# A change to a kernel

A Trainium2 kernel in Tile for eight cores. Each change is traced through the code before it is run; then its result is given, and at the end why.

## The inputs

From the reference program:

~~~python
D_MODEL = 2048
BATCH = 1
SEQ = 128
DEPTH = 1
DEC_BATCH = 1
DEC_SEQ = 512
PAST_LEN = 128
GRID_W = 64
N_HEADS = 8
QK_NOPE_DIM = 128
ROPE_DIM = 64
V_DIM = 128
KV_RANK = 256
ATTN_W = N_HEADS * V_DIM
CONV_W = D_MODEL - ATTN_W
CONV_K = 3
Q_COLS = N_HEADS * (QK_NOPE_DIM + ROPE_DIM)
IN_COLS = Q_COLS + KV_RANK + ROPE_DIM + 3 * CONV_W
D_FF = -(-8 * D_MODEL // (3 * 256)) * 256
Q_BLOCK = 128
ROPE_THETA = 10000.0
EPS = 1e-6
kernel_name = "hybrid_mla_shortconv_diffusion_step"
_drawn_inputs = setup_float32
def setup_float32(seed: int = 0) -> dict:
    key = jax.random.key(0)
    ks = jax.random.split(key, 24)
    f32 = jnp.float32
    def nrm(k, shape, s=1.0):
        return jax.random.normal(k, shape, f32) * s
    def gain(k, shape):
        return 1.0 + 0.05 * jax.random.normal(k, shape, f32)
    return {
        'x_prompt': nrm(ks[0], (BATCH, SEQ, D_MODEL)),
        'x_sample': nrm(ks[1], (DEC_BATCH, DEC_SEQ, D_MODEL)),
        'cache_ckv': nrm(ks[2], (DEC_BATCH, DEPTH, PAST_LEN, KV_RANK)),
        'cache_krope': nrm(ks[3], (DEC_BATCH, DEPTH, PAST_LEN, ROPE_DIM)),
        'c': nrm(ks[4], (DEC_BATCH, D_MODEL)),
        'c_ctx': nrm(ks[5], (D_MODEL,)),
        'w_ada': nrm(ks[6], (DEPTH, D_MODEL, 6 * D_MODEL), 0.5 * D_MODEL ** -0.5),
        'b_ada': nrm(ks[7], (DEPTH, 6 * D_MODEL), 0.02),
        'g_norm1': gain(ks[8], (DEPTH, D_MODEL)),
        'w_in': nrm(ks[9], (DEPTH, D_MODEL, IN_COLS), D_MODEL ** -0.5),
        'g_kv': gain(ks[10], (DEPTH, KV_RANK)),
        'w_uk': nrm(ks[11], (DEPTH, KV_RANK, N_HEADS, QK_NOPE_DIM), KV_RANK ** -0.5),
        'w_uv': nrm(ks[12], (DEPTH, KV_RANK, N_HEADS, V_DIM), KV_RANK ** -0.5),
        'w_conv': nrm(ks[13], (DEPTH, CONV_K, CONV_W), CONV_K ** -0.5),
        'g_attn_out': gain(ks[14], (DEPTH, ATTN_W)),
        'g_conv_out': gain(ks[15], (DEPTH, CONV_W)),
        'w_out': nrm(ks[16], (DEPTH, D_MODEL, D_MODEL), D_MODEL ** -0.5),
        'g_norm2': gain(ks[17], (DEPTH, D_MODEL)),
        'w_gate_up': nrm(ks[18], (DEPTH, D_MODEL, 2 * D_FF), D_MODEL ** -0.5),
        'w_down': nrm(ks[19], (DEPTH, D_FF, D_MODEL), D_FF ** -0.5),
        'g_final': gain(ks[20], (D_MODEL,)),
    }
def setup_float32(seed=0):
    import zlib
    import numpy as np
    out = dict(_drawn_inputs(seed))
    spreads = {}
    factors = {'cache_krope': 3.351, 'g_attn_out': 5.654, 'g_conv_out': 5.62, 'g_norm2': 4.099}
    for name, (base, spread) in spreads.items():
        noise = np.random.default_rng([zlib.crc32(name.encode()), seed]).standard_normal(out[name].shape)
        drawn = base * np.exp(spread * noise) if base else spread * noise
        out[name] = __import__('jax').numpy.asarray(drawn.astype(out[name].dtype))
    for name, factor in factors.items():
        out[name] = (out[name] * factor).astype(out[name].dtype)
    return out
def setup_inputs():
    return {k: jnp.asarray(v).astype(jnp.bfloat16) for k, v in setup_float32(0).items()}
~~~

## The kernel

This version passes the check below. Parts that the changes do not touch are left out, as marked.

~~~python
import numpy as np
import ml_dtypes
from concourse import mybir
import concourse.bass as bass
BF = mybir.dt.bfloat16
F32 = mybir.dt.float32
AF = mybir.ActivationFunctionType
ALU = mybir.AluOpType
AX = mybir.AxisListType
EPS = 1e-6
ALL8 = ("core_a", "core_b", "hbm")
GROUPS = [list(range(8))]
SCALE = float((128 + 64) ** -0.5)
def input_shard_spec():
    return {
        "x_sample": (None, ALL8, None),
        "x_prompt": (None, ALL8, None),
        "g_norm1": (None, ALL8),
        "g_norm2": (None, ALL8),
        "g_attn_out": (None, ALL8),
        "g_conv_out": (None, ALL8),
        "w_conv": (None, None, ALL8),
# ... lines 23 to 27 left out
def _constants():
    bf = ml_dtypes.bfloat16
    ident = np.eye(128, dtype=np.float32)
# ... lines 31 to 47 left out
    cols = np.tile(np.arange(64, dtype=np.float32), 8)
# ... lines 49 to 57 left out
def kernel(tc, ins, outs):
    nc = tc.nc
    PE, ACT, DVE, PL, SP = nc.tensor, nc.scalar, nc.vector, nc.gpsimd, nc.sync
# ... lines 61 to 63 left out
    def dep(inst, after):
        tc.add_manual_dep(inst.ins, after.ins.name,
                          mybir.DependencyInfo(mybir.DependencyClass.Sync, mybir.DependencyReason.DATA),
                          reason="pace")
    with tc.sbuf_pool(name="sb", bufs=1) as pool, \
# ... lines 69 to 71 left out
        def at(name, shape, dt, off):
            return pool.tile(shape, dt, name=name, offset=off)
        def nbytes(shape, dt):
            n = 1
            for s in shape[1:]:
                n *= s
            n *= 4 if dt == F32 else 2
            return (n + 63) // 64 * 64
        class Region:
            def __init__(self, size):
                self.base = top[0]
                self.size = size
                top[0] += size
                self.cur = 0
            def reset(self):
                self.cur = 0
            def __call__(self, name, shape, dt):
                t = at(name, shape, dt, self.base + self.cur)
                self.cur += nbytes(shape, dt)
                assert self.cur <= self.size, (name, self.cur, self.size)
                return t
        def big():
            return psb.tile([128, 1024], F32, name="big")
        def small(shape, dt):
            return pss.tile(shape, dt, name="small")
        R1 = Region(47104)
        R1b = Region(32768)
        R2 = Region(46 * 1024)
        RM = Region(20480)
        RY = Region(20608)
        RP = Region(212800 - top[0])
        cb = RP("cb", [128, 624], BF)
        ident = cb[:, 0:128]
# ... lines 105 to 112 left out
        vecT = RP("vecT", [128, 21], F32)
# ... lines 114 to 118 left out
        modT = RP("modT", [128, 3, 2, 2], F32)
# ... lines 120 to 128 left out
        X2o = RP("X2o", [128, 5, 256], BF)
        Rn = RP("Rn", [128, 640], F32)
        rowc = RP("rowc", [1, 640], BF)
        rowa = RP("rowa", [1, 640], BF)
        rowy = RP("rowy", [1, 640], BF)
        rg_c = RP("rg_c", [8, 640], BF)
        rg_a = RP("rg_a", [8, 640], BF)
        rg_y = RP("rg_y", [8, 640], BF)
        crow = RP("crow", [32, 128], BF)
        cg = RP("cg", [128, 8, 2, 80], BF)
        yl = [RP(f"yl{m}", [128, 642], BF) for m in range(2)]
        sqt = RP("sqt", [128, 640], BF)
# ... lines 141 to 148 left out
        wq = R1("wq", [128, 16, 256], BF)
        adaX = [ada1[0], ada1[1], at("ada_2", [128, 16, 256], BF, R1.base + 24576), at("ada_5", [128, 16, 256], BF, R1.base + 24576 + 10240)]
        ckT = at("ckT", [128, 2, 640], BF, R1.base + 16384 + 4096)
        hown = R1("hown", [128, 16, 80], BF)
        wcv = [R1b(f"wcv{i}", [128, 16, 128], BF) for i in range(3)]
        hg = [R1b(f"hg{i}", [128, 8, 4, 80], BF) for i in range(4)]
        mc = RM("mc", [128, 8, 640], BF)
        ma = RM("ma", [128, 8, 640], BF)
# ... lines 157 to 171 left out
        V = R2("V", [128, 6, 128], BF)
# ... lines 173 to 175 left out
        P = [R2(f"P{i}", [128, 640], BF) for i in range(5)]
        PT = R2("PT", [128, 5, 512], BF)
        PTp = R2("PTp", [128, 128], BF)
        xTo = R2("xTo", [128, 16, 80], BF)
        oa = R2("oa", [128, 640], BF)
        cvr = R2("cvr", [128, 640], BF)
        cvs = R2("cvs", [128, 640], BF)
# ... lines 183 to 201 left out
        PL.memset(zp[:, 642:643], 0.0)
        def ada_src(a, k0, k1):
            return ins["w_ada"][0, k0 * 128:k1 * 128, bass.ds(pid * 256 + a * 2048, 256)].rearrange("(k p) n -> p k n", p=128)
        GN1, BAD, GN2, GAT, GCV, WCV = 0, 2, 14, 16, 17, 18
        for a in (1, 0):
            for h in range(2):
                SP.dma_start(out=ada1[a][:, 8 * h:8 * h + 8, :], in_=ada_src(a, 8 * h, 8 * h + 8))
            if a == 1:
                SP.dma_start(out=rowsA[0:2, :], in_=ins["g_norm1"][0].rearrange("(m p) -> m p", p=128))
                b6 = ins["b_ada"][0].rearrange("(a q) -> a q", a=6)
                for m in range(2):
                    SP.dma_start(out=rowsA[2 + 6 * m:8 + 6 * m, :], in_=b6[:, bass.ds(pid * 256 + m * 128, 128)])
        def w_in_src(c0, n, dyn, k0=0, k1=16):
            c = bass.ds(pid * dyn + c0, n) if dyn else slice(c0, c0 + n)
            return ins["w_in"][0, k0 * 128:k1 * 128, c].rearrange("(k p) n -> p k n", p=128)
        def ld_wq(h):
            return SP.dma_start(out=wq[:, 8 * h:8 * h + 8, :], in_=w_in_src(0, 256, 192, 8 * h, 8 * h + 8))
        ld_wq(0)
        def rsq(dst, src, tmp):
            n = src.shape[0]
            ACT.activation(tmp, src, AF.Ln, bias=eps_t[0:n, :])
            ACT.activation(dst, tmp, AF.Exp, scale=-0.5)
        def warm(n, cols=512):
            pw = small([128, 512], F32)
            for _ in range(n):
                PE.matmul(pw[:, 0:cols], lhsT=ident, rhs=cb[:, 0:cols], start=True, stop=True)
        ACT.activation(xhat[:], x_own[:], AF.Square, scale=float(2048 ** -0.5), accum_out=st[0:80, 0:1])
        rsq(st[0:80, 1:2], st[0:80, 0:1], st[0:80, 1:2])
        for h in range(2):
            px = small([128, 8, 80], BF)
            for k in range(8):
                PE.transpose(px[:, k, :], x_own[:, (8 * h + k) * 128:(8 * h + k + 1) * 128], ident[0:80, 0:80])
            DVE.tensor_copy(xTo[:, 8 * h:8 * h + 8, :], px[:])
        pt = small([128, 32], BF)
        PE.transpose(pt[:], crow[:], ident[0:32, 0:32])
        ACT.activation(sgc[:], pt[:], AF.Exp, scale=-1.0)
        DVE.tensor_scalar(xhat[:], x_own[:], st[0:80, 1:2], None, ALU.mult)
        DVE.tensor_scalar(sgc[:], sgc[:], 1.0, None, ALU.add)
        DVE.reciprocal(sgc[:], sgc[:])
        DVE.tensor_tensor(cT[:].rearrange("p g k -> p (g k)"), pt[:], sgc[:], ALU.mult)
        ACT.dma_start(out=rowsB[0:2, :], in_=ins["g_norm2"][0].rearrange("(m p) -> m p", p=128))
        ACT.dma_start(out=rowsB[2:3, :], in_=ins["g_attn_out"][:, :])
        ACT.dma_start(out=rowsB[3:4, :], in_=ins["g_conv_out"][:, :])
        ACT.dma_start(out=rowsB[4:7, :], in_=ins["w_conv"][0])
        warm(5)
        pm = big()
        pmv = pm[:].rearrange("p (m x) -> p m x", m=2)
        def ada_mm(a, h):
            for m in range(2):
                for k in range(8 * h, 8 * h + 8):
                    PE.matmul(pmv[:, m, 2 * a:2 * a + 2], lhsT=ada1[a][:, k, m * 128:(m + 1) * 128], rhs=cT[:, :, k],
                              start=(k == 0), stop=(k == 15))
        for h in range(2):
            px = small([128, 8, 80], BF)
            for k in range(8):
                PE.transpose(px[:, k, :], xhat[:, (8 * h + k) * 128:(8 * h + k + 1) * 128], ident[0:80, 0:80])
            DVE.tensor_copy(hown[:, 8 * h:8 * h + 8, :], px[:])
        ada_mm(1, 0)
        warm(1)
        ada_mm(1, 1)
        pt = small([128, 14], BF)
        PE.transpose(pt[:], rowsA[:], ident[0:14, 0:14])
        DVE.tensor_copy(vecT[:, 0:14], pt[:])
        warm(2)
        ada_mm(0, 0)
        warm(2)
        ada_mm(0, 1)
        def bcol(a):
            return vecT[:, BAD:BAD + 12].rearrange("p (m a) -> p m a", m=2)[:, :, a].unsqueeze(2).broadcast_to([128, 2, 2])
        DVE.tensor_tensor(blk[:, :, 0, :], pmv[:, :, 2:4], bcol(1), ALU.add)
        DVE.scalar_tensor_tensor(blk[:, :, 0, :], blk[:, :, 0, :], 1.0,
                                 vecT[:, GN1:GN1 + 2].unsqueeze(2).broadcast_to([128, 2, 2]), ALU.add, ALU.mult)
        blk_done = DVE.tensor_tensor(blk[:, :, 1, :], pmv[:, :, 0:2], bcol(0), ALU.add)
        cc_cm = tc.collective(
            replica_groups=GROUPS, sems=16,
            shared_outs=[modg[:]] + [t[:] for t in hg] + [xr[:], cg[:], mc[:], ma[:], rg_c[:], rg_a[:], rg_y[:], g2all[:], X2o[:]]
            + [t[:] for t in yg])
        cc = cc_cm.__enter__()
        sem = iter(cc.sems)
        def send(out, in_, **kw):
            s = next(sem)
            n = cc.remote_dma_broadcast_einops(out, in_, remote_sem=s, **kw)
            cc.wait_inc(s, n, acquire=[out])
        send(modg[:], blk[:].rearrange("p m a g -> p (m a g)"), repeat="R p x -> S p R x")
        mv = modg[:].rearrange("p r (m a g) -> p (r m) a g", m=2, a=2)
        mods = []
        for c in range(4):
            for g, lo, hi in ((1, 0, 64), (0, 64, 80)):
                k = 4 * c
                hv = hown[:, k:k + 2, lo:hi]
                DVE.tensor_tensor(hv, hv, mv[:, k:k + 2, 0, g].unsqueeze(2).broadcast_to([128, 2, hi - lo]), ALU.mult)
                last = DVE.tensor_tensor(hv, hv, mv[:, k:k + 2, 1, g].unsqueeze(2).broadcast_to([128, 2, hi - lo]), ALU.add)
                for k in range(4 * c + 2, 4 * c + 4):
                    ACT.activation(hown[:, k, lo:hi], hown[:, k, lo:hi], AF.Identity, bias=mv[:, k, 1, g:g + 1], scale=mv[:, k, 0, g:g + 1])
            mods.append(last)
            send(hg[c][:], hown[:, 4 * c:4 * c + 4, :], repeat="R p k t -> S p R k t")
        dep(ld_wq(1), mods[0])
        for h in range(2):
            dep(SP.dma_start(out=wckv[:, 8 * h:8 * h + 8, :], in_=w_in_src(1536, 320, 0, 8 * h, 8 * h + 8)), mods[3])
        for h in range(2):
            PL.tensor_copy(wq[:, 8 * h:8 * h + 8, 192:256], wckv[:, 8 * h:8 * h + 8, 256:320])
        def ld_conv(i, after=None):
            for h in range(2):
                d = SP.dma_start(out=wcv[i][:, 8 * h:8 * h + 8, :], in_=w_in_src(1856 + 1024 * i, 128, 128, 8 * h, 8 * h + 8))
                if after is not None:
                    dep(d, after)
        ld_conv(2)
        SP.dma_start(out=gkv[:], in_=ins["g_kv"][0:1, :].broadcast_to([80, 256]))
        SP.dma_start(out=cos_f[:], in_=cf_d[0:64, 0:1024])
        pt = small([128, 7], BF)
        PE.transpose(pt[:], rowsB[:], ident[0:7, 0:7])
        DVE.tensor_copy(vecT[:, 14:21], pt[:])
        def hs(k, prompt):
            t = hg[k // 4]
            return t[:, :, k % 4, 64:80] if prompt else t[:, :, k % 4, 0:64]
        def step(ps, w, c0, k):
            PE.matmul(ps[:, 0:512], lhsT=w[:, k, c0:c0 + 128], rhs=hs(k, 0), start=(k == 0), stop=(k == 15))
            return PE.matmul(ps[:, 512:640], lhsT=w[:, k, c0:c0 + 128], rhs=hs(k, 1), start=(k == 0), stop=(k == 15))
        def part(ps, w, k0, k1, c0=0):
            for k in range(k0, k1):
                last = step(ps, w, c0, k)
            return last
# ... lines 324 to 340 left out
        SP.dma_start(out=ckc[:], in_=ins["cache_ckv"][0, 0])
        SP.dma_start(out=krc[:], in_=ins["cache_krope"][0, 0])
        SP.dma_start(out=wuk[:], in_=ins["w_uk"][0, :, 0, :].rearrange("(k p) n -> p k n", p=128))
        SP.dma_start(out=wuv[:], in_=ins["w_uv"][0, :, 0, :].rearrange("(k p) n -> p k n", p=128))
# ... lines 345 to 375 left out
        def ld_ada(a, buf, after):
            for h in range(2):
                dep(SP.dma_start(out=adaX[buf][:, 8 * h:8 * h + 8, :], in_=ada_src(a, 8 * h, 8 * h + 8)), after)
        ld_ada(2, 0, u_end)
        ld_ada(4, 1, u_end)
        def scores(i):
            s = big()
            if i < 4:
                q0, segs = i * 128, ((0, 512), (512, 640))
            else:
                q0, segs = 512, ((640, 768),)
            o = segs[0][0]
            for a, b in segs:
                PE.matmul(s[:, a - o:b - o], lhsT=qn[:, q0:q0 + 128], rhs=kT[:, a:b], start=True, stop=False)
                PE.matmul(s[:, a - o:b - o], lhsT=qr[:, q0:q0 + 128], rhs=krT[:, a:b], start=False, stop=True)
            n = segs[-1][1] - o
            c = 8 + 4 * i
            DVE.reduce_max(st[:, c:c + 1], s[:, 0:n], axis=AX.X)
            DVE.tensor_scalar(st[:, c + 1:c + 2], st[:, c:c + 1], -SCALE, None, ALU.mult)
            ACT.activation(P[i][:, 0:n], s[:, 0:n], AF.Exp, bias=st[:, c + 1:c + 2], scale=SCALE, accum_out=st[:, c + 2:c + 3])
            DVE.reciprocal(st[:, c + 3:c + 4], st[:, c + 2:c + 3])
            DVE.tensor_scalar(P[i][:, 0:n], P[i][:, 0:n], st[:, c + 3:c + 4], None, ALU.mult)
        def transp(i):
            if i < 4:
                pp = small([128, 5, 128], BF)
                for t in range(5):
                    PE.transpose(pp[:, t, :], P[i][:, t * 128:(t + 1) * 128], ident)
                ACT.copy(PT[:, :, i * 128:(i + 1) * 128], pp[:])
            else:
                pp = small([128, 128], BF)
                PE.transpose(pp[:], P[4][:, 0:128], ident)
                ACT.copy(PTp[:], pp[:])
        pcg = big()
        g_mid = part(pcg, wcv[1], 0, 4)
        pc = small([128, 3, 128], BF)
        for r in range(2):
            PE.transpose(pc[:, r, :], ckc[:, r * 128:(r + 1) * 128], ident)
        PE.transpose(pc[0:64, 2, :], krc[:], ident)
        DVE.tensor_copy(ckcT[:], pc[:, 0:2, :])
        DVE.tensor_copy(krT[:, 512:640], pc[0:64, 2, :])
        pk = big()
        for r in range(2):
            PE.matmul(pk[:, 0:512], lhsT=wuk[:, r, :], rhs=ckT[:, r, 0:512], start=(r == 0), stop=(r == 1))
        for r in range(2):
            PE.matmul(pk[:, 512:640], lhsT=wuk[:, r, :], rhs=ckcT[:, r, :], start=(r == 0), stop=(r == 1))
        for r in range(2):
            PE.matmul(pk[:, 640:768], lhsT=wuk[:, r, :], rhs=ckT[:, r, 512:640], start=(r == 0), stop=(r == 1))
        ACT.copy(kT[:], pk[:, 0:768])
        part(pcg, wcv[1], 4, 10)
        pv = big()
        for i in range(6):
            for r in range(2):
                l = ckcT[:, r, :] if i == 4 else ckT[:, r, (0 if i < 4 else 512) + (i % 5) * 128:(0 if i < 4 else 512) + (i % 5) * 128 + 128]
                PE.matmul(pv[:, i * 128:(i + 1) * 128], lhsT=l, rhs=wuv[:, r, :], start=(r == 0), stop=(r == 1))
        ACT.copy(V[:].rearrange("p i d -> p (i d)"), pv[:, 0:768])
        scores(0)
        g_end = part(pcg, wcv[1], 10, 16)
        ld_ada(3, 2, g_mid)
        for h in range(2):
            dep(SP.dma_start(out=wo[:, 8 * h:8 * h + 8, :], in_=ins["w_out"][0, 1024 * h:1024 * h + 1024, :].rearrange("(k p) n -> p k n", p=128)), g_end)
        DVE.tensor_tensor(zp[:, 1:513], pcg[:, 0:512], us[:, 0:512], ALU.mult)
        DVE.tensor_tensor(zp[:, 514:642], pcg[:, 512:640], us[:, 512:640], ALU.mult)
        ACT.activation(yc[:], zp[:, 0:641], AF.Copy, scale=vecT[:, WCV:WCV + 1])
        DVE.scalar_tensor_tensor(yc[:], zp[:, 1:642], vecT[:, WCV + 1:WCV + 2], yc[:], ALU.mult, ALU.add)
        DVE.scalar_tensor_tensor(yc[:], zp[:, 2:643], vecT[:, WCV + 2:WCV + 3], yc[:], ALU.mult, ALU.add)
        def rowsum(row, sqs):
            pw = small([1, 512], F32)
            pw2 = small([1, 128], F32)
            for i, q in enumerate(sqs):
                PE.matmul(pw[:], lhsT=ones_c[:], rhs=q[:, 0:512], start=(i == 0), stop=(i == len(sqs) - 1))
                PE.matmul(pw2[:], lhsT=ones_c[:], rhs=q[:, 512:640], start=(i == 0), stop=(i == len(sqs) - 1))
            ACT.copy(row[:, 0:512], pw[:])
            return ACT.copy(row[:, 512:640], pw2[:])
        def ada_step(pm, n, k):
            for m in range(2):
                PE.matmul(pm[:, 512 * m:512 * m + 2], lhsT=adaX[n][:, k, m * 128:(m + 1) * 128], rhs=cT[:, :, k],
                          start=(k == 0), stop=(k == 15))
        def ada_fin(pm, n, a):
            return DVE.tensor_tensor(modT[:, n, :, :], pm[:].rearrange("p (m x) -> p m x", m=2)[:, :, 0:2], bcol(a), ALU.add)
        pbg = big()
        part(pbg, wcv[0], 0, 4)
        transp(0)
        scores(1)
        part(pbg, wcv[0], 4, 10)
        transp(1)
        scores(2)
        b_end = part(pbg, wcv[0], 10, 16)
        DVE.tensor_tensor(cvr[:, 0:512], pbg[:, 0:512], yc[:, 0:512], ALU.mult)
        DVE.tensor_tensor(cvr[:, 512:640], pbg[:, 512:640], yc[:, 513:641], ALU.mult)
        DVE.tensor_scalar(cvs[:], cvr[:], vecT[:, GCV:GCV + 1], None, ALU.mult)
        send(mc[:], cvs[:], repeat="R p t -> S p R t")
        scores(3)
        transp(2)
        scores(4)
        ACT.activation(sqt[:], cvr[:], AF.Square)
        pm = big()
        for k in range(16):
            ada_step(pm, 0, k)
            if k % 4 == 3:
                warm(1)
        ada_fin(pm, 0, 2)
        rowsum(rowc, [sqt])
        send(rg_c[:], rowc[:], repeat="R p t -> S (R p) t")
        transp(3)
        transp(4)
        pc = small([128, 2, 128], BF)
        for r in range(2):
            PE.transpose(pc[:, r, :], ckT[:, r, 512:640], ident)
        DVE.tensor_copy(cn_out[:], pc[:].rearrange("p r n -> p (r n)"))
        pc = small([128, 64], BF)
        PE.transpose(pc[:], krT[:, 640:768], ident[0:64, 0:64])
        DVE.tensor_copy(kn_out[:], pc[:])
        po = big()
        for t in range(5):
            PE.matmul(po[:, 0:512], lhsT=V[:, t, :], rhs=PT[:, t, :], start=(t == 0), stop=(t == 4))
        PE.matmul(po[:, 512:640], lhsT=V[:, 5, :], rhs=PTp[:], start=True, stop=True)
        oa_ev = DVE.tensor_scalar(oa[:], po[:, 0:640], vecT[:, GAT:GAT + 1], None, ALU.mult)
        send(ma[:], oa[:], repeat="R p t -> S p R t")
        ACT.activation(cvr[:], po[:, 0:640], AF.Square)
        R2.reset()
        Rb = R2("Rb", [128, 2, 640], F32)
        Tc = R2("Tc", [128, 2, 640], F32)
        Ty = R2("Ty", [128, 2, 640], F32)
        vv = R2("vv", [128, 640], F32)
        x2b = R2("x2b", [128, 2, 640], BF)
        X2t = R2("X2t", [128, 5, 256], BF)
        sqy = [R2(f"sqy{m}", [128, 640], BF) for m in range(2)]
        r2_ffn = R2.cur
        def rstd(dst, rg, ones):
            pb = big()
            PE.matmul(pb[:, 0:512], lhsT=ones[:], rhs=rg[:, 0:512], start=True, stop=True)
            PE.matmul(pb[:, 512:640], lhsT=ones[:], rhs=rg[:, 512:640], start=True, stop=True)
            rsq(dst, pb[:, 0:640], dst)
        def wout(ps, m, src, base, r0=0, r1=8):
            for r in range(r0, r1):
                w = wo[:, base + r, m * 128:(m + 1) * 128]
                PE.matmul(ps[:, 0:512], lhsT=w, rhs=src[:, r, 0:512], start=(r == 0), stop=(r == 7))
                PE.matmul(ps[:, 512:640], lhsT=w, rhs=src[:, r, 512:640], start=(r == 0), stop=(r == 7))
        groups = ((1, 0, 512), (0, 512, 640))
        def seg(ap, g):
            return ap.rearrange("p (r t) -> p r t", r=8)
        GR = [R2(f"GR{i}", [128, 640], F32) for i in range(2)]
        def conv_fin(m, pa):
            DVE.tensor_tensor(vv[:], pa[:, 0:640], Rb[:, 1, :], ALU.mult)
            for g, lo, hi in groups:
                xv = xr[:, m, :, 0:64] if g else xr[:, m, :, 64:80]
                DVE.scalar_tensor_tensor(seg(Tc[:, m, lo:hi], g), seg(vv[:, lo:hi], g), modT[:, 0, m, g:g + 1], xv, ALU.mult, ALU.add)
            for g, lo, hi in groups:
                DVE.tensor_scalar(Ty[:, m, lo:hi], Tc[:, m, lo:hi], modT[:, 1, m, g:g + 1], None, ALU.mult)
        def attn_fin(m, pa):
            DVE.tensor_tensor(vv[:], pa[:, 0:640], GR[1][:], ALU.mult)
            last = DVE.tensor_tensor(yl[m][:, 0:640], vv[:], Ty[:, m, :], ALU.add)
            send(yg[m][:], yl[m][:], repeat="R p t -> S p R t")
            DVE.tensor_tensor(vv[:], pa[:, 0:640], GR[0][:], ALU.mult)
            DVE.tensor_tensor(x2[:, m, :], vv[:], Tc[:, m, :], ALU.add)
            ACT.activation(sqy[m][:], x2[:, m, :], AF.Square)
            ACT.copy(x2b[:, m, :], x2[:, m, :])
            return last
        def gr_mk(m):
            for g, lo, hi in groups:
                ACT.activation(GR[0][:, lo:hi], Rb[:, 0, lo:hi], AF.Copy, scale=modT[:, 0, m, g:g + 1])
            for g, lo, hi in groups:
                ACT.activation(GR[1][:, lo:hi], GR[0][:, lo:hi], AF.Copy, scale=modT[:, 1, m, g:g + 1])
        pms = [psb.tile([128, 1024], F32, name="big") for _ in range(1)]
        pa = big()
        wout(pa, 0, mc, 8, 0, 3)
        rowsum(rowa, [cvr])
        send(rg_a[:], rowa[:], repeat="R p t -> S (R p) t")
        for r in range(3, 8):
            wout(pa, 0, mc, 8, r, r + 1)
            for k in range(4 * (r - 3), min(16, 4 * (r - 3) + 4)):
                ada_step(pms[0], 1, k)
        ada_fin(pms[0], 1, 4)
        DVE.scalar_tensor_tensor(modT[:, 1, :, :], modT[:, 1, :, :], 1.0,
                                 vecT[:, GN2:GN2 + 2].unsqueeze(2).broadcast_to([128, 2, 2]), ALU.add, ALU.mult)
        rstd(Rb[:, 1, :], rg_c, ones_h)
        pm = big()
        for k in range(16):
            ada_step(pm, 2, k)
            if k % 4 == 3:
                warm(1)
        ada3_done = ada_fin(pm, 2, 3)
        for m in range(2):
            DVE.tensor_copy(yl[m][:, 640:642], modT[:, 2, m, :])
        conv_fin(0, pa)
        pa = big()
        wout(pa, 0, ma, 0, 0, 2)
        rstd(Rb[:, 0, :], rg_a, ones_h)
        gr_mk(0)
        wout(pa, 0, ma, 0, 2, 8)
        attn_fin(0, pa)
        gr_mk(1)
        pa = big()
        wout(pa, 1, mc, 8)
        conv_fin(1, pa)
        pa = big()
        wout(pa, 1, ma, 0)
        y_last = attn_fin(1, pa)
        R1.reset()
        R1b.reset()
        ada5 = at("ada5", [128, 16, 256], BF, R1b.base + 24576)
        guA = R1("guA", [128, 16, 2, 256], BF)
        guB = R1("guB", [128, 16, 960], BF)
        wd = R1b("wd", [128, 5, 2048], BF)
        wd5 = R1b("wd5", [64, 2048], BF)
        def gu_src(i, c0, n, k0, k1):
            return ins["w_gate_up"][0, k0 * 128:k1 * 128, bass.ds(pid * 704 + i * 5632 + c0, n)].rearrange("(k p) n -> p k n", p=128)
        for i in range(2):
            for h in range(2):
                dep(SP.dma_start(out=guA[:, 8 * h:8 * h + 8, i, :], in_=gu_src(i, 0, 256, 8 * h, 8 * h + 8)), ada3_done)
        SP.dma_start(out=bsel[:], in_=cf_d[:, 1024:1152])
        SP.dma_start(out=gF[:], in_=bass.AP(tensor=ins["g_final"], offset=0, ap=[[256, 8], [0, 16], [1, 256]]))
        SP.dma_start(out=b2row[:], in_=ins["b_ada"][0:1, bass.ds(pid * 256 + 5 * 2048, 256)].broadcast_to([2, 256]))
        SP.dma_start(out=outs[2][0, 0], in_=cn_out[:])
        SP.dma_start(out=outs[3][0, 0], in_=kn_out[:])
        def ld_guB(h, after):
            for i in range(2):
                dep(SP.dma_start(out=guB[:, 4 * h:4 * h + 4, 512 * i:512 * i + 448], in_=gu_src(i, 256, 448, 4 * h, 4 * h + 4)), after)
        ld_guB(0, y_last)
        RM.reset()
        act = RM("act", [128, 6, 640], BF)
        Sj = [RM(f"Sj{i}", [128, 2048], BF) for i in range(2)]
        tg = [R2(f"tg{i}", [128, 640], F32) for i in range(2)]
        tu = [R2(f"tu{i}", [128, 640], F32) for i in range(2)]
        sg = [R2(f"sg{i}", [128, 640], BF) for i in range(2)]
        def gu_w(kind, k, i):
            if kind == 2:
                return guB[:, k, 384:512]
            if i < 2:
                return guA[:, k, kind, i * 128:(i + 1) * 128]
            return guB[:, k, 512 * kind + (i - 2) * 128:512 * kind + (i - 1) * 128]
        def ffn_mm(ps, kind, i, m):
            for r in range(8):
                k = 2 * r + m
                w = gu_w(kind, k, i)
                s, e = (m == 0 and r == 0), (m == 1 and r == 7)
                PE.matmul(ps[:, 0:512], lhsT=w, rhs=yg[m][:, r, 0:512], start=s, stop=e)
                last = PE.matmul(ps[:, 512:642], lhsT=w, rhs=yg[m][:, r, 512:642], start=s, stop=e)
            return last
        def ffn_out(i, pg, pu, n):
            b = i % 2
            u0 = 128 - n
            DVE.tensor_tensor(tg[b][0:n, :], pg[0:n, 0:640], Rn[0:n, :], ALU.mult)
            DVE.tensor_copy(bias[0:n, 4 * b:4 * b + 2], pg[0:n, 640:642])
            DVE.tensor_copy(bias[0:n, 4 * b + 2:4 * b + 4], pu[u0:128, 640:642])
            for g, lo, hi in groups:
                ACT.activation(sg[b][0:n, lo:hi], tg[b][0:n, lo:hi], AF.Silu, bias=bias[0:n, 4 * b + g:4 * b + g + 1])
            DVE.tensor_tensor(tu[b][0:n, :], pu[u0:128, 0:640], Rn[u0:128, :], ALU.mult)
            for g, lo, hi in groups:
                DVE.scalar_tensor_tensor(act[0:n, i, lo:hi], tu[b][0:n, lo:hi], bias[0:n, 4 * b + 2 + g:4 * b + 3 + g],
                                         sg[b][0:n, lo:hi], ALU.add, ALU.mult)
        rowy_ev = rowsum(rowy, sqy)
        send(rg_y[:], rowy[:], repeat="R p t -> S (R p) t")
        for h in range(1, 4):
            ld_guB(h, rowy_ev)
        PL.tensor_copy(guB[:, :, 448:512], guB[:, :, 896:960])
        for h in range(2):
            SP.dma_start(out=ada5[:, 8 * h:8 * h + 8, :], in_=ada_src(5, 8 * h, 8 * h + 8))
        for j in range(5):
            px = small([128, 2, 128], BF)
            for m in range(2):
                PE.transpose(px[:, m, :], x2b[:, m, j * 128:(j + 1) * 128], ident)
            DVE.tensor_copy(X2t[:, j, :], px[:].rearrange("p m n -> p (m n)"))
        send(X2o[:], X2t[:], rearrange="R (S t) j n -> S (R t) j n")
        def rstd_y():
            for lo, hi in ((0, 512), (512, 640)):
                pb = small([128, hi - lo], F32)
                PE.matmul(pb[:], lhsT=ones_d[:], rhs=rg_y[:, lo:hi], start=True, stop=True)
                ACT.activation(Rn[:, lo:hi], pb[:], AF.Ln, bias=eps_t[:])
            ACT.activation(Rn[:], Rn[:], AF.Exp, scale=-0.5)
            ACT.preload_act_table_set("silu_and_others")
        pre = [big(), big(), big()]
        ffn_mm(pre[0], 0, 0, 0)
        ffn_mm(pre[1], 1, 0, 0)
        ffn_mm(pre[2], 0, 1, 0)
        rstd_y()
        ffn_mm(pre[0], 0, 0, 1)
        ffn_mm(pre[1], 1, 0, 1)
        ffn_out(0, pre[0], pre[1], 128)
        for i in range(1, 5):
            if i == 1:
                pgs = [pre[2], big()]
                ffn_mm(pgs[0], 0, 1, 1)
            else:
                pgs = [big(), big()]
                for m in range(2):
                    ffn_mm(pgs[0], 0, i, m)
            for m in range(2):
                f_last = ffn_mm(pgs[1], 1, i, m)
            ffn_out(i, pgs[0], pgs[1], 128)
            if i == 1:
                for t in range(5):
                    dep(SP.dma_start(out=wd[:, t, :], in_=ins["w_down"][0, t * 128:(t + 1) * 128, :]), f_last)
                SP.dma_start(out=wd5[:], in_=ins["w_down"][0, 640:704, :])
            if i == 2:
                pg = small([2, 256], F32)
                for k in range(16):
                    PE.matmul(pg[:], lhsT=cT[:, :, k], rhs=ada5[:, k, :], start=(k == 0), stop=(k == 15))
                DVE.tensor_tensor(g2row[:], pg[:], b2row[:], ALU.add)
                send(g2all[:], g2row[:], repeat="R p n -> S (R p) n")
            if i == 3:
                for g in range(2):
                    pg = small([128, 256], F32)
                    PE.matmul(pg[:], lhsT=selg[0:16, g, :], rhs=g2all[:], start=True, stop=True)
                    ACT.copy(G2[:, g, :], pg[:])
        p5 = big()
        for m in range(2):
            ffn_mm(p5, 2, 5, m)
        ffn_out(5, p5, p5, 64)
        cc_cm.__exit__(None, None, None)
        R1.reset()
        Gj = [R1(f"Gj{j}", [128, 2048], BF) for j in range(5)]
        Yj = [R1(f"Yj{j}", [128, 8, 256], BF) for j in range(5)]
        zt = [at(f"zt{i}", [128, 256], F32, R2.base + i * 1024) for i in range(2)]
        zs = [at(f"zs{i}", [128, 256], F32, R2.base + 2048 + i * 1024) for i in range(2)]
        yo = [at(f"yo{i}", [128, 256], BF, R2.base + 4096 + i * 512) for i in range(2)]
        cc_cm = tc.collective(replica_groups=GROUPS, sems=15, shared_outs=[t[:] for t in Gj] + [t[:] for t in Yj])
        cc = cc_cm.__enter__()
        sem = iter(cc.sems)
        def down(j, h):
            pd = big()
            for t in range(6):
                l = act[:, t, j * 128:(j + 1) * 128] if t < 5 else act[0:64, 5, j * 128:(j + 1) * 128]
                for n in range(2):
                    c0 = h * 1024 + n * 512
                    w = wd[:, t, c0:c0 + 512] if t < 5 else wd5[:, c0:c0 + 512]
                    PE.matmul(pd[:, n * 512:(n + 1) * 512], lhsT=l, rhs=w, start=(t == 0), stop=(t == 5))
            c0 = h * 1024
            ACT.copy(Sj[j % 2][:, c0:c0 + 512], pd[:, 0:512])
            DVE.tensor_copy(Sj[j % 2][:, c0 + 512:c0 + 1024], pd[:, 512:1024])
            send(Gj[j][:, c0:c0 + 1024], Sj[j % 2][:, c0:c0 + 1024], rearrange="R (S t) n -> S (R t) n")
        def fin_a(j):
            b = j % 2
            pz = small([128, 256], F32)
            for b in range(2):
                for q in range(4):
                    c = 2 * q + b
                    PE.matmul(pz[32 * q:32 * q + 32, :], lhsT=wide[:, 16 * (1 - b):16 * (1 - b) + 32], rhs=Gj[j][:, c * 256:(c + 1) * 256],
                              start=(b == 0), stop=(b == 1), tile_position=(0, 32 * q))
            b = j % 2
# ... lines 716 to 719 left out
        def fin_b(j):
            b = j % 2
            pq = small([128, 1], F32)
            PE.matmul(pq[:], lhsT=bsel[:], rhs=st[:, 32 + j:33 + j], start=True, stop=True)
            DVE.tensor_scalar(st[:, 40 + j:41 + j], pq[:], EPS, None, ALU.add)
            PL.tensor_tensor(st[:, 48 + j:49 + j], st[:, 40 + j:41 + j], mhalf[:], ALU.pow)
            DVE.scalar_tensor_tensor(yo[b][:], zt[b][:], st[:, 48 + j:49 + j], gF[:], ALU.mult, ALU.mult)
            send(Yj[j][:], yo[b][:], repeat="R (c t) n -> S (R t) c n", sizes={"c": 8})
            dst = outs[1][0, j * 128:(j + 1) * 128, :] if j < 4 else outs[0][0]
            SP.dma_start(out=dst, in_=Yj[j][:].rearrange("p c n -> p (c n)"))
# ... lines 730 to 740 left out
~~~

## The check

Each version is built for the chip and then run in the instruction-level simulator with its race detector on. The run must end, and the outputs must be finite and agree with the reference within bounds. A version can fail by a data race, a semaphore race, a deadlock, NaN or inf, wrong values, a read of memory that it has not written, or a refusal by the build. The simulator fills memory that was never written with NaN and refuses most reads of bytes that still belong to an earlier tile. Tile gives a tile its slot at its first write; tiles of one tag take their slots in the order in which the code first writes them, while other ready work may be reordered; a deadlock over slots is found when the kernel is built. The race detector takes semaphore waits and drains, with what follows from them, as order. Queue order serves between TensorE's matmuls and transposes, except in the row-tile case below; on another engine it does not order a compute instruction's write after an earlier compute instruction's read, whatever the distance. It also counts as data races, when nothing orders them, two engines on one PSUM bank and 32-partition quadrant, reads included; two matmuls from different row tiles of one tiling mode into one bank and quadrant; and two Pool instructions in which different Q7 cores both read or both write the same 16 partitions, the cores being counted from each operand's start partition. A wait on an engine's compute instruction covers its earlier compute instructions. Most reads of SBUF or PSUM bytes last written under another tensor's name are refused, padding included.

## Change 1, to the kernel above

~~~diff
--- before.py
+++ after.py
@@ -214,9 +214,10 @@
         def w_in_src(c0, n, dyn, k0=0, k1=16):
             c = bass.ds(pid * dyn + c0, n) if dyn else slice(c0, c0 + n)
             return ins["w_in"][0, k0 * 128:k1 * 128, c].rearrange("(k p) n -> p k n", p=128)
-        def ld_wq(h):
-            return SP.dma_start(out=wq[:, 8 * h:8 * h + 8, :], in_=w_in_src(0, 256, 192, 8 * h, 8 * h + 8))
-        ld_wq(0)
+        def ld_wq(k0, k1):
+            return SP.dma_start(out=wq[:, k0:k1, :], in_=w_in_src(0, 256, 192, k0, k1))
+        ld_wq(0, 8)
+        ld_wq(8, 12)
         def rsq(dst, src, tmp):
             n = src.shape[0]
             ACT.activation(tmp, src, AF.Ln, bias=eps_t[0:n, :])
@@ -243,7 +244,6 @@
         ACT.dma_start(out=rowsB[2:3, :], in_=ins["g_attn_out"][:, :])
         ACT.dma_start(out=rowsB[3:4, :], in_=ins["g_conv_out"][:, :])
         ACT.dma_start(out=rowsB[4:7, :], in_=ins["w_conv"][0])
-        warm(5)
         pm = big()
         pmv = pm[:].rearrange("p (m x) -> p m x", m=2)
         def ada_mm(a, h):
@@ -257,14 +257,11 @@
                 PE.transpose(px[:, k, :], xhat[:, (8 * h + k) * 128:(8 * h + k + 1) * 128], ident[0:80, 0:80])
             DVE.tensor_copy(hown[:, 8 * h:8 * h + 8, :], px[:])
         ada_mm(1, 0)
-        warm(1)
         ada_mm(1, 1)
         pt = small([128, 14], BF)
         PE.transpose(pt[:], rowsA[:], ident[0:14, 0:14])
         DVE.tensor_copy(vecT[:, 0:14], pt[:])
-        warm(2)
         ada_mm(0, 0)
-        warm(2)
         ada_mm(0, 1)
         def bcol(a):
             return vecT[:, BAD:BAD + 12].rearrange("p (m a) -> p m a", m=2)[:, :, a].unsqueeze(2).broadcast_to([128, 2, 2])
@@ -286,16 +283,17 @@
         mv = modg[:].rearrange("p r (m a g) -> p (r m) a g", m=2, a=2)
         mods = []
         for c in range(4):
+            n = 2 if c == 0 else 4
             for g, lo, hi in ((1, 0, 64), (0, 64, 80)):
                 k = 4 * c
-                hv = hown[:, k:k + 2, lo:hi]
-                DVE.tensor_tensor(hv, hv, mv[:, k:k + 2, 0, g].unsqueeze(2).broadcast_to([128, 2, hi - lo]), ALU.mult)
-                last = DVE.tensor_tensor(hv, hv, mv[:, k:k + 2, 1, g].unsqueeze(2).broadcast_to([128, 2, hi - lo]), ALU.add)
-                for k in range(4 * c + 2, 4 * c + 4):
+                hv = hown[:, k:k + n, lo:hi]
+                DVE.tensor_tensor(hv, hv, mv[:, k:k + n, 0, g].unsqueeze(2).broadcast_to([128, n, hi - lo]), ALU.mult)
+                last = DVE.tensor_tensor(hv, hv, mv[:, k:k + n, 1, g].unsqueeze(2).broadcast_to([128, n, hi - lo]), ALU.add)
+                for k in range(4 * c + n, 4 * c + 4):
                     ACT.activation(hown[:, k, lo:hi], hown[:, k, lo:hi], AF.Identity, bias=mv[:, k, 1, g:g + 1], scale=mv[:, k, 0, g:g + 1])
             mods.append(last)
             send(hg[c][:], hown[:, 4 * c:4 * c + 4, :], repeat="R p k t -> S p R k t")
-        dep(ld_wq(1), mods[0])
+        dep(ld_wq(12, 16), mods[0])
         for h in range(2):
             dep(SP.dma_start(out=wckv[:, 8 * h:8 * h + 8, :], in_=w_in_src(1536, 320, 0, 8 * h, 8 * h + 8)), mods[3])
         for h in range(2):
@@ -405,8 +403,6 @@
                 pp = small([128, 128], BF)
                 PE.transpose(pp[:], P[4][:, 0:128], ident)
                 ACT.copy(PTp[:], pp[:])
-        pcg = big()
-        g_mid = part(pcg, wcv[1], 0, 4)
         pc = small([128, 3, 128], BF)
         for r in range(2):
             PE.transpose(pc[:, r, :], ckc[:, r * 128:(r + 1) * 128], ident)
@@ -421,7 +417,8 @@
         for r in range(2):
             PE.matmul(pk[:, 640:768], lhsT=wuk[:, r, :], rhs=ckT[:, r, 512:640], start=(r == 0), stop=(r == 1))
         ACT.copy(kT[:], pk[:, 0:768])
-        part(pcg, wcv[1], 4, 10)
+        pcg = big()
+        g_mid = part(pcg, wcv[1], 0, 4)
         pv = big()
         for i in range(6):
             for r in range(2):
@@ -429,7 +426,10 @@
                 PE.matmul(pv[:, i * 128:(i + 1) * 128], lhsT=l, rhs=wuv[:, r, :], start=(r == 0), stop=(r == 1))
         ACT.copy(V[:].rearrange("p i d -> p (i d)"), pv[:, 0:768])
         scores(0)
+        part(pcg, wcv[1], 4, 10)
+        scores(1)
         g_end = part(pcg, wcv[1], 10, 16)
+        transp(0)
         ld_ada(3, 2, g_mid)
         for h in range(2):
             dep(SP.dma_start(out=wo[:, 8 * h:8 * h + 8, :], in_=ins["w_out"][0, 1024 * h:1024 * h + 1024, :].rearrange("(k p) n -> p k n", p=128)), g_end)
@@ -452,32 +452,53 @@
                           start=(k == 0), stop=(k == 15))
         def ada_fin(pm, n, a):
             return DVE.tensor_tensor(modT[:, n, :, :], pm[:].rearrange("p (m x) -> p m x", m=2)[:, :, 0:2], bcol(a), ALU.add)
+        scores(2)
         pbg = big()
-        part(pbg, wcv[0], 0, 4)
-        transp(0)
-        scores(1)
-        part(pbg, wcv[0], 4, 10)
+        part(pbg, wcv[0], 0, 6)
         transp(1)
-        scores(2)
-        b_end = part(pbg, wcv[0], 10, 16)
+        scores(3)
+        part(pbg, wcv[0], 6, 12)
+        transp(2)
+        scores(4)
+        b_end = part(pbg, wcv[0], 12, 16)
         DVE.tensor_tensor(cvr[:, 0:512], pbg[:, 0:512], yc[:, 0:512], ALU.mult)
         DVE.tensor_tensor(cvr[:, 512:640], pbg[:, 512:640], yc[:, 513:641], ALU.mult)
-        DVE.tensor_scalar(cvs[:], cvr[:], vecT[:, GCV:GCV + 1], None, ALU.mult)
+        cvs_ev = DVE.tensor_scalar(cvs[:], cvr[:], vecT[:, GCV:GCV + 1], None, ALU.mult)
         send(mc[:], cvs[:], repeat="R p t -> S p R t")
-        scores(3)
-        transp(2)
-        scores(4)
-        ACT.activation(sqt[:], cvr[:], AF.Square)
+        transp(3)
+        transp(4)
         pm = big()
         for k in range(16):
             ada_step(pm, 0, k)
+        ada_fin(pm, 0, 2)
+        ACT.activation(sqt[:], cvr[:], AF.Square)
+        po = big()
+        for t in range(5):
+            PE.matmul(po[:, 0:512], lhsT=V[:, t, :], rhs=PT[:, t, :], start=(t == 0), stop=(t == 4))
+        PE.matmul(po[:, 512:640], lhsT=V[:, 5, :], rhs=PTp[:], start=True, stop=True)
+        oa_ev = DVE.tensor_scalar(oa[:], po[:, 0:640], vecT[:, GAT:GAT + 1], None, ALU.mult)
+        send(ma[:], oa[:], repeat="R p t -> S p R t")
+        ACT.activation(cvr[:], po[:, 0:640], AF.Square)
+        pm = big()
+        for k in range(16):
+            ada_step(pm, 1, k)
             if k % 4 == 3:
                 warm(1)
-        ada_fin(pm, 0, 2)
+        ada_fin(pm, 1, 4)
+        DVE.scalar_tensor_tensor(modT[:, 1, :, :], modT[:, 1, :, :], 1.0,
+                                 vecT[:, GN2:GN2 + 2].unsqueeze(2).broadcast_to([128, 2, 2]), ALU.add, ALU.mult)
         rowsum(rowc, [sqt])
         send(rg_c[:], rowc[:], repeat="R p t -> S (R p) t")
-        transp(3)
-        transp(4)
+        rowsum(rowa, [cvr])
+        send(rg_a[:], rowa[:], repeat="R p t -> S (R p) t")
+        pm = big()
+        for k in range(16):
+            ada_step(pm, 2, k)
+            if k % 4 == 3:
+                warm(1)
+        ada3_done = ada_fin(pm, 2, 3)
+        for m in range(2):
+            DVE.tensor_copy(yl[m][:, 640:642], modT[:, 2, m, :])
         pc = small([128, 2, 128], BF)
         for r in range(2):
             PE.transpose(pc[:, r, :], ckT[:, r, 512:640], ident)
@@ -485,13 +506,6 @@
         pc = small([128, 64], BF)
         PE.transpose(pc[:], krT[:, 640:768], ident[0:64, 0:64])
         DVE.tensor_copy(kn_out[:], pc[:])
-        po = big()
-        for t in range(5):
-            PE.matmul(po[:, 0:512], lhsT=V[:, t, :], rhs=PT[:, t, :], start=(t == 0), stop=(t == 4))
-        PE.matmul(po[:, 512:640], lhsT=V[:, 5, :], rhs=PTp[:], start=True, stop=True)
-        oa_ev = DVE.tensor_scalar(oa[:], po[:, 0:640], vecT[:, GAT:GAT + 1], None, ALU.mult)
-        send(ma[:], oa[:], repeat="R p t -> S p R t")
-        ACT.activation(cvr[:], po[:, 0:640], AF.Square)
         R2.reset()
         Rb = R2("Rb", [128, 2, 640], F32)
         Tc = R2("Tc", [128, 2, 640], F32)
@@ -536,34 +550,17 @@
                 ACT.activation(GR[0][:, lo:hi], Rb[:, 0, lo:hi], AF.Copy, scale=modT[:, 0, m, g:g + 1])
             for g, lo, hi in groups:
                 ACT.activation(GR[1][:, lo:hi], GR[0][:, lo:hi], AF.Copy, scale=modT[:, 1, m, g:g + 1])
-        pms = [psb.tile([128, 1024], F32, name="big") for _ in range(1)]
         pa = big()
-        wout(pa, 0, mc, 8, 0, 3)
-        rowsum(rowa, [cvr])
-        send(rg_a[:], rowa[:], repeat="R p t -> S (R p) t")
-        for r in range(3, 8):
-            wout(pa, 0, mc, 8, r, r + 1)
-            for k in range(4 * (r - 3), min(16, 4 * (r - 3) + 4)):
-                ada_step(pms[0], 1, k)
-        ada_fin(pms[0], 1, 4)
-        DVE.scalar_tensor_tensor(modT[:, 1, :, :], modT[:, 1, :, :], 1.0,
-                                 vecT[:, GN2:GN2 + 2].unsqueeze(2).broadcast_to([128, 2, 2]), ALU.add, ALU.mult)
+        wout(pa, 0, mc, 8)
         rstd(Rb[:, 1, :], rg_c, ones_h)
-        pm = big()
-        for k in range(16):
-            ada_step(pm, 2, k)
-            if k % 4 == 3:
-                warm(1)
-        ada3_done = ada_fin(pm, 2, 3)
-        for m in range(2):
-            DVE.tensor_copy(yl[m][:, 640:642], modT[:, 2, m, :])
         conv_fin(0, pa)
+        warm(4)
         pa = big()
         wout(pa, 0, ma, 0, 0, 2)
         rstd(Rb[:, 0, :], rg_a, ones_h)
         gr_mk(0)
         wout(pa, 0, ma, 0, 2, 8)
-        attn_fin(0, pa)
+        y_first = attn_fin(0, pa)
         gr_mk(1)
         pa = big()
         wout(pa, 1, mc, 8)
@@ -571,18 +568,21 @@
         pa = big()
         wout(pa, 1, ma, 0)
         y_last = attn_fin(1, pa)
+        warm(4)
         R1.reset()
         R1b.reset()
-        ada5 = at("ada5", [128, 16, 256], BF, R1b.base + 24576)
-        guA = R1("guA", [128, 16, 2, 256], BF)
+        guA = R1b("guA", [128, 16, 2, 256], BF)
+        ada5 = R1b("ada5", [128, 16, 256], BF)
+        wd4 = R1b("wd4", [128, 2048], BF)
+        wd5 = R1b("wd5", [64, 2048], BF)
+        wd03 = R1("wd03", [128, 4, 2048], BF)
         guB = R1("guB", [128, 16, 960], BF)
-        wd = R1b("wd", [128, 5, 2048], BF)
-        wd5 = R1b("wd5", [64, 2048], BF)
+        wd = [wd03[:, t, :] for t in range(4)] + [wd4[:], wd5[:]]
         def gu_src(i, c0, n, k0, k1):
             return ins["w_gate_up"][0, k0 * 128:k1 * 128, bass.ds(pid * 704 + i * 5632 + c0, n)].rearrange("(k p) n -> p k n", p=128)
         for i in range(2):
             for h in range(2):
-                dep(SP.dma_start(out=guA[:, 8 * h:8 * h + 8, i, :], in_=gu_src(i, 0, 256, 8 * h, 8 * h + 8)), ada3_done)
+                dep(SP.dma_start(out=guA[:, 8 * h:8 * h + 8, i, :], in_=gu_src(i, 0, 256, 8 * h, 8 * h + 8)), y_first if i else oa_ev)
         SP.dma_start(out=bsel[:], in_=cf_d[:, 1024:1152])
         SP.dma_start(out=gF[:], in_=bass.AP(tensor=ins["g_final"], offset=0, ap=[[256, 8], [0, 16], [1, 256]]))
         SP.dma_start(out=b2row[:], in_=ins["b_ada"][0:1, bass.ds(pid * 256 + 5 * 2048, 256)].broadcast_to([2, 256]))
@@ -591,7 +591,6 @@
         def ld_guB(h, after):
             for i in range(2):
                 dep(SP.dma_start(out=guB[:, 4 * h:4 * h + 4, 512 * i:512 * i + 448], in_=gu_src(i, 256, 448, 4 * h, 4 * h + 4)), after)
-        ld_guB(0, y_last)
         RM.reset()
         act = RM("act", [128, 6, 640], BF)
         Sj = [RM(f"Sj{i}", [128, 2048], BF) for i in range(2)]
@@ -624,19 +623,6 @@
             for g, lo, hi in groups:
                 DVE.scalar_tensor_tensor(act[0:n, i, lo:hi], tu[b][0:n, lo:hi], bias[0:n, 4 * b + 2 + g:4 * b + 3 + g],
                                          sg[b][0:n, lo:hi], ALU.add, ALU.mult)
-        rowy_ev = rowsum(rowy, sqy)
-        send(rg_y[:], rowy[:], repeat="R p t -> S (R p) t")
-        for h in range(1, 4):
-            ld_guB(h, rowy_ev)
-        PL.tensor_copy(guB[:, :, 448:512], guB[:, :, 896:960])
-        for h in range(2):
-            SP.dma_start(out=ada5[:, 8 * h:8 * h + 8, :], in_=ada_src(5, 8 * h, 8 * h + 8))
-        for j in range(5):
-            px = small([128, 2, 128], BF)
-            for m in range(2):
-                PE.transpose(px[:, m, :], x2b[:, m, j * 128:(j + 1) * 128], ident)
-            DVE.tensor_copy(X2t[:, j, :], px[:].rearrange("p m n -> p (m n)"))
-        send(X2o[:], X2t[:], rearrange="R (S t) j n -> S (R t) j n")
         def rstd_y():
             for lo, hi in ((0, 512), (512, 640)):
                 pb = small([128, hi - lo], F32)
@@ -646,12 +632,25 @@
             ACT.preload_act_table_set("silu_and_others")
         pre = [big(), big(), big()]
         ffn_mm(pre[0], 0, 0, 0)
+        ffn_mm(pre[2], 0, 1, 0)
+        rowy_ev = rowsum(rowy, sqy)
+        send(rg_y[:], rowy[:], repeat="R p t -> S (R p) t")
+        for h in range(4):
+            ld_guB(h, rowy_ev)
+        PL.tensor_copy(guB[:, :, 448:512], guB[:, :, 896:960])
+        for h in range(2):
+            SP.dma_start(out=ada5[:, 8 * h:8 * h + 8, :], in_=ada_src(5, 8 * h, 8 * h + 8))
         ffn_mm(pre[1], 1, 0, 0)
-        ffn_mm(pre[2], 0, 1, 0)
+        ffn_mm(pre[0], 0, 0, 1)
         rstd_y()
-        ffn_mm(pre[0], 0, 0, 1)
         ffn_mm(pre[1], 1, 0, 1)
         ffn_out(0, pre[0], pre[1], 128)
+        for j in range(5):
+            px = small([128, 2, 128], BF)
+            for m in range(2):
+                PE.transpose(px[:, m, :], x2b[:, m, j * 128:(j + 1) * 128], ident)
+            DVE.tensor_copy(X2t[:, j, :], px[:].rearrange("p m n -> p (m n)"))
+        send(X2o[:], X2t[:], rearrange="R (S t) j n -> S (R t) j n")
         for i in range(1, 5):
             if i == 1:
                 pgs = [pre[2], big()]
@@ -664,9 +663,8 @@
                 f_last = ffn_mm(pgs[1], 1, i, m)
             ffn_out(i, pgs[0], pgs[1], 128)
             if i == 1:
-                for t in range(5):
-                    dep(SP.dma_start(out=wd[:, t, :], in_=ins["w_down"][0, t * 128:(t + 1) * 128, :]), f_last)
-                SP.dma_start(out=wd5[:], in_=ins["w_down"][0, 640:704, :])
+                for t in range(6):
+                    dep(SP.dma_start(out=wd[t], in_=ins["w_down"][0, t * 128:min(704, (t + 1) * 128), :]), f_last)
             if i == 2:
                 pg = small([2, 256], F32)
                 for k in range(16):
@@ -698,7 +696,7 @@
                 l = act[:, t, j * 128:(j + 1) * 128] if t < 5 else act[0:64, 5, j * 128:(j + 1) * 128]
                 for n in range(2):
                     c0 = h * 1024 + n * 512
-                    w = wd[:, t, c0:c0 + 512] if t < 5 else wd5[:, c0:c0 + 512]
+                    w = wd[t][:, c0:c0 + 512]
                     PE.matmul(pd[:, n * 512:(n + 1) * 512], lhsT=l, rhs=w, start=(t == 0), stop=(t == 5))
             c0 = h * 1024
             ACT.copy(Sj[j % 2][:, c0:c0 + 512], pd[:, 0:512])
~~~

### Trace

1. The diff, in order.
   - `ld_wq` takes a k range. k 8..12 now loads at the start, and 12..16 after `mods[0]`.
   - `warm` calls around `ada_mm` go (tag "small").
   - The modulation loop puts 2 k's (c=0) or 4 k's (c=1..3) on DVE; ACT keeps the rest.
   - `pcg` is first written after `pk`. `scores`, `transp` and `part` interleave anew (tags "big", "small").
   - `po`, the ada 1 and ada 2 chains, `rowsum(rowa)` and their sends move earlier. The send order becomes mc, ma, rg_c, rg_a.
   - `pms` goes and two `warm(4)` come in.
   - R1 and R1b are laid out anew: `guA`, `ada5`, `wd4`, `wd5` in R1b; `wd03`, `guB` in R1. `wd` becomes a list of APs.
   - `guA` loads wait on `oa_ev` / `y_first`; all `guB` loads wait on `rowy_ev`.
   - `pre` first-write order is 0, 2, 1. rg_y goes after two `ffn_mm`, X2o after `ffn_out(0)`.
   - `w_down` loads and `down` use `wd[t]`.

2. wq. `ld_wq(0, 8)`, `(8, 12)` and `(12, 16)` cover 16 k's once each. Columns end at 7*192+256 = 1600, inside `IN_COLS`. The Pool copies into columns 192:256 come later in the code over the same tile, so the tracked write-after-write holds them. Closed.

3. Modulation. For c=0, n=2: k 0..1 on DVE, 2..3 on ACT. For c=1, k 4..7 on DVE; for c=3, 12..15, with `range(16, 16)` empty. `mv[:, 12:16, 0, g]` stays inside 16 entries, since (r m) has uniform step 4. Shapes are [128,4,64] and [128,4,16], and both inputs start at partition 0. Each `send(hg[c]...)` follows the four writes. Closed.

4. "big" slots. The pool's `bufs` is left out, but each tile is 4 KiB (two of eight banks) and `pre` holds three at once. Take three. First writes: pk, pcg, pv, s0, s1, s2, pbg, s3, s4. pcg keeps one slot until the `zp` products. s0 takes pk's after `ACT.copy(kT...)`, s1 takes pv's, s2 takes s0's. pbg takes a slot freed by pcg or s1; s3 and s4 cycle beside it. Then pm, po, pm, pm are each evacuated before a third successor. `pre` is written 0, 2, 1; `ffn_out(0...)` frees 0 and 1, and `pgs = [pre[2], big()]` needs one. No cycle here.

5. Accumulation groups. Each `step` writes columns 0:512 in one bank and 512:640 in the next. scores and `ada_step` use their own tiles. In these tiles no `start` falls into another open group's bank. Closed by the separate `big()` tiles.

6. cvr. DVE writes it, `ACT.activation(sqt[:], cvr[:]...)` reads it, then ACT writes po's square, then `rowsum(rowa, [cvr])` reads it. All are tracked under one name. `Rb` in the reset R2 is first written by `rstd`, later. Closed.

7. Early ada 1 and ada 2. `ld_ada(4, 1, u_end)` and `ld_ada(3, 2, g_mid)` stand before their `ada_step` reads. `modT[:, 1]` gets its `GN2` gain before `conv_fin`, and `yl[:, 640:642]` is written before the send in `attn_fin`. Every core runs the same send order, and `next(sem)` is still called the same number of times. Closed.

8. New layout sums. R1: wd03 4*4096 = 16384, guB 16*960*2 = 30720, total 47104 of 47104. R1b: 16384 + 8192 + 4096 + 4096 = 32768 of 32768. Both fit exactly.

9. Loads of the new layout. guA covers wcv0..2 (12288 bytes) and hg[0]; their last reads are in `part(pbg, wcv[0], 12, 16)`, before `oa_ev`. ada5 lies over hg[0..2], read by the same chain. Kind 1 of guA is read first by `ffn_mm(pre[1], 1, 0, 0)`, after its load. `wd[5]` is [64, 2048], loaded with rows 640:704, and meets `act[0:64, 5, ...]`. `wd[t][:, c0:c0 + 512]` is [128, 512] for t<5. Shapes are legal.

10. Question: how long does wd03 have to live, and who takes R1 next? After the first collective exits, the unchanged lines run `R1.reset()`, then `Gj = [R1(f"Gj{j}", [128, 2048], BF) for j in range(5)]`. Gj0 is R1 bytes 0..4095, Gj1 4096..8191, Gj2 8192..12287, Gj3 12288..16383, Gj4 16384..20479, and Yj 20480..40959. wd03 is bytes 0..16383: t=0 is exactly Gj0 and t=3 exactly Gj3. Before, guA lay there, and the last read of guA is in `ffn_mm` for i=1. Now `down` reads wd03 after Gj is created.

11. Trips of `down`. down(0,0) reads wd03 t=0..3 columns 0:1024, writes Sj[0], and sends into `Gj[0][:, 0:1024]`, the bytes of wd03 t=0 columns 0:1024. down(1,0) must read those columns again as weights, and down(4,1) still reads all four t. No line copies the weights elsewhere. The old tile is live across the new tile's first write.

12. How it is met. A new tile at these bytes gets its place only when the old tile is released, and a release depends on all accessors of the old tile. Gj[0] therefore waits on wd03's release, which waits on the `down` matmuls through j=4. Those need earlier sends: `down(2, h)` writes `Sj[0]`, which the send of Gj[0] must have read first. That send, and the collective entry naming Gj in `shared_outs`, need Gj's place. So Gj[0] waits for wd03's release, which waits for down(2..4), which waits for Sj[0], which waits for the send into Gj[0]. The cycle closes on every schedule. The call order of `down` is left out, but every j must run, and the cycle needs only j=0 and j=2.

13. If placement did not gate this way, a peer's broadcast into Gj0 would have nothing ordering it after this core's wd03 reads (a race), and down(1,0) would read bytes written under Gj0's name. Either fails too, but later than the build.

14. Remaining places. Yj covers only dead guB. R2 ends at 43520 of 47104. X2t and x2b do not overlap tg, tu or sg, so the late X2o transposes are sound. `rowsum` and `rstd_y` take small tiles in the old pattern. The two `warm(4)` write only a scratch tile.

15. Weighing. One certain fault: wd03 sits under Gj0..Gj3 while `down` still needs it. The forecast is a circular wait over the space, found when the kernel is built. A data race or a read of another tile's bytes is the alternative if the overlap is not gated.

Verdict before the run: it deadlocks (chance of passing: 4 in 100).

### Result

The version deadlocked.

~~~text
concourse.bass_interp.DeadlockException: Deadlock detected!
Tile Gj0_1574 (needed by I-1590, InstRemoteDMABroadcastHostgenTriggerAnt from kernel.py::691) is waiting for a slot of tag 'offset=0 bytes=4096 bufs=1 align_bytes=32' of pool 'sb' (bufs=1); live tiles on the bytes of that tag's free slots: wd03_1060.
Tile Gj1_1575 (needed by I-1590, InstRemoteDMABroadcastHostgenTriggerAnt from kernel.py::691) is waiting for a slot of tag 'offset=4096 bytes=4096 bufs=1 align_bytes=32' of pool 'sb' (bufs=1); live tiles on the bytes of that tag's free slots: wd03_1060.
Tile Gj2_1576 (needed by I-1590, InstRemoteDMABroadcastHostgenTriggerAnt from kernel.py::691) is waiting for a slot of tag 'offset=8192 bytes=4096 bufs=1 align_bytes=32' of pool 'sb' (bufs=1); live tiles on the bytes of that tag's free slots: wd03_1060.
Tile Gj3_1577 (needed by I-1590, InstRemoteDMABroadcastHostgenTriggerAnt from kernel.py::691) is waiting for a slot of tag 'offset=12288 bytes=4096 bufs=1 align_bytes=32' of pool 'sb' (bufs=1); live tiles on the bytes of that tag's free slots: wd03_1060.
If tiles on the same bytes must be live at the same time, give one of them other bytes, for example with offset= or a larger ring window.
Core 0, ins I-1591, InstRegisterAlu from kernel.py::691 deadlocked waiting for instruction I-1590, InstRemoteDMABroadcastHostgenTriggerAnt from kernel.py::691 to start in instruction I-1591
Core 0, ins I-1607, InstRemoteDMABroadcastHostgenTriggerAnt from kernel.py::280 deadlocked waiting for instruction I-1590, InstRemoteDMABroadcastHostgenTriggerAnt from kernel.py::691 to complete in instruction I-1607
Core 0, ins I-1607, InstRemoteDMABroadcastHostgenTriggerAnt from kernel.py::280 deadlocked waiting for instruction I-1591, InstRegisterAlu from kernel.py::691 to start in instruction I-1607
[cut]
~~~

## Trying a fix

Steps 10 and 12 found it: the message has Gj0 to Gj3, offsets 0, 4096, 8192 and 12288, waiting for live wd03_1060. I-1590 at line 691, the second collective's entry, needs them. A repair must place both receive sets on dead bytes and spare wd03, wd4 and wd5.

~~~diff
--- before.py
+++ after.py
@@ -683,6 +683,6 @@
         cc_cm.__exit__(None, None, None)
         R1.reset()
-        Gj = [R1(f"Gj{j}", [128, 2048], BF) for j in range(5)]
-        Yj = [R1(f"Yj{j}", [128, 8, 256], BF) for j in range(5)]
+        Gj = [at(f"Gj{j}", [128, 2048], BF, R1.base + 16384 + j * 4096) for j in range(5)]
+        Yj = [at(f"Yj{j}", [128, 8, 256], BF, R1b.base + j * 4096) for j in range(5)]
         zt = [at(f"zt{i}", [128, 256], F32, R2.base + i * 1024) for i in range(2)]
         zs = [at(f"zs{i}", [128, 256], F32, R2.base + 2048 + i * 1024) for i in range(2)]
~~~

Gj takes R1 bytes 16384 to 36864, all over guB, last read for p5. Yj takes R1b bytes 0 to 20480, over guA and half of ada5, last read at i=1 and i=2; wd4 starts at 24576. Every release precedes the second collective, so the cycle opens. The remaining risk is a race elsewhere in the reordered chains, which the build's deadlock would have hidden, or a conflict in left-out lines. Chance of passing: 87 in 100.

The patched version passed the check.

The run confirms that Gj over `guB` and Yj over `guA` and `ada5` let the build finish, and that the check then finds no second fault; the patched version was not run on a chip. The patch cures the fault for the check and keeps the whole change. It adds no manual dependency. The two changed lines were not tested apart, and no other printed line needs the same mending.

## Why change 1 failed

The deciding rule comes from the message: a tile waits while another tile is live on its bytes. The collective needs every Gj placed on entry, while `wd03` is released only after its last reader, a `down` matmul, which comes after that entry. The last `down` matmuls cannot run ahead of the entry. The copies of `down(2, h)` into `Sj[0]` wait for the sends of j=0, which wait for the entry, and until those copies run the "big" tiles of j=2 keep slots that later matmuls on `wd03` need. The calls of `down` are left out, so this path takes j in rising order and three "big" slots. Before the change these bytes held `guA`, last read in `ffn_mm` for i=1, and `wd` lay in R1b, so no reader of either was left on the bytes that Gj claimed.

On a chip. The build stops while the instructions are being ordered, so no program exists and nothing reaches a chip.

The trace in hindsight. The forecast before the run was right, and the cause was the real one. Steps 10 to 12 decided it: `wd03` still has to serve `down` when the collective claims Gj.

Step 9 is false where it says of wcv0..2 and hg[0] "their last reads are in `part(pbg, wcv[0], 12, 16)`". With `t = hg[k // 4]`, k 12..15 read hg[3]. hg[0] is last read at k=3, in `part(pbg, wcv[0], 0, 6)`, and wcv[1] in `g_end`. The reads are earlier, so its conclusion stands. Step 3's "the four writes" holds for c=1..3 only: for c=0 eight writes come before the send, four on DVE and four on ACT. The send follows them all, so that conclusion stands too.

Step 12 is false where it says "the cycle needs only j=0 and j=2". The release of `wd03` waits for matmuls, and the matmuls of `down(2, h)` write `pd` and not `Sj[0]`. It is the copies after them that wait for `Sj[0]`, and what they block is the matmuls of a later j, which need a "big" slot. All five j run, so the deadlock stands.

Step 4 guessed three "big" slots, and step 12 admitted the left-out `down` order. The result settles step 13's doubt: placement does gate, so its race and stale read were not run. The trace named no independent second fault, and the patched version showed none.

To carry over. When buffers are moved between regions, check every later `reset()` and reuse of both regions for tiles whose readers come after the new tile is claimed. A collective claims all its `shared_outs` on entry, before any send inside it.
